# A change to a kernel

A Trainium2 kernel in Tile. Each change is traced through the code before it is run; then its result is given, and at the end why.

## The inputs

From the reference program:

~~~python
D_MODEL = 1024
BATCH = 1
SEQ = 512
DEPTH = 1
N_META = 16
GDN_HEADS = 8
GDN_DK = 128
GDN_DV = 128
CONV_WIDTH = 4
CHUNK = 64
ATT_HEADS = 8
ATT_KV_HEADS = 2
ATT_HD = 128
ATT_GROUP = ATT_HEADS // ATT_KV_HEADS
IDX_HEADS = 8
IDX_HD = 64
TOPK_MAX = 256
Q_BLOCK = 128
ROPE_THETA = 10000.0
D_FF = 4 * D_MODEL
EPS = 1e-6
GDN_QK_W = GDN_HEADS * GDN_DK
GDN_V_W = GDN_HEADS * GDN_DV
ATT_Q_W = ATT_HEADS * ATT_HD
ATT_KV_W = ATT_KV_HEADS * ATT_HD
SPLITS = (GDN_QK_W, GDN_QK_W, GDN_V_W, GDN_V_W, GDN_HEADS, GDN_HEADS,
          ATT_Q_W, ATT_KV_W, ATT_KV_W, IDX_HEADS * IDX_HD, IDX_HD, IDX_HEADS,
          D_MODEL, D_MODEL)
N_IN = sum(SPLITS)
kernel_name = "hybrid_gdn_dsa_gated_block"
_drawn_inputs = setup_inputs
def setup_inputs(seed: int = 0) -> dict:
    key = jax.random.key(seed)
    ks = jax.random.split(key, 20)
    f32 = jnp.float32
    def nrm(k, shape, scale):
        return jax.random.normal(k, shape, f32) * scale
    def gain(k, shape):
        return 1.0 + 0.02 * jax.random.normal(k, shape, f32)
    dt = jnp.exp(jax.random.uniform(ks[5], (DEPTH, GDN_HEADS), f32, math.log(1e-3), math.log(1e-1)))
    return {
        "x": jax.random.normal(ks[0], (BATCH, SEQ, D_MODEL), f32),
        "meta_tokens": nrm(ks[1], (N_META, D_MODEL), 1.0),
        "pre_mix_norm": gain(ks[2], (DEPTH, D_MODEL)),
        "w_in": nrm(ks[3], (DEPTH, D_MODEL, N_IN), D_MODEL ** -0.5),
        "conv_w": nrm(ks[4], (DEPTH, CONV_WIDTH, 2 * GDN_QK_W + GDN_V_W), CONV_WIDTH ** -0.5),
        "a_log": jnp.log(jax.random.uniform(ks[6], (DEPTH, GDN_HEADS), f32, 1.0, 16.0)),
        "dt_bias": jnp.log(jnp.expm1(dt)),
        "gdn_norm": gain(ks[7], (DEPTH, GDN_DV)),
        "w_branch_gdn": nrm(ks[8], (DEPTH, GDN_V_W, D_MODEL), GDN_V_W ** -0.5),
        "w_branch_dsa": nrm(ks[9], (DEPTH, ATT_Q_W, D_MODEL), ATT_Q_W ** -0.5),
        "w_out": nrm(ks[10], (DEPTH, D_MODEL, D_MODEL), D_MODEL ** -0.5),
        "post_mix_norm": gain(ks[11], (DEPTH, D_MODEL)),
        "pre_mlp_norm": gain(ks[12], (DEPTH, D_MODEL)),
        "w_up": nrm(ks[13], (DEPTH, D_MODEL, D_FF), D_MODEL ** -0.5),
        "w_down": nrm(ks[14], (DEPTH, D_FF, D_MODEL), D_FF ** -0.5),
        "post_mlp_norm": gain(ks[15], (DEPTH, D_MODEL)),
    }
def setup_inputs(seed=0):
    import zlib
    import numpy as np
    out = dict(_drawn_inputs(seed))
    spreads = {}
    factors = {'gdn_norm': 3.797, 'post_mix_norm': 3.79, 'pre_mlp_norm': 13.824, 'post_mlp_norm': 17.705}
    for name, (base, spread) in spreads.items():
        noise = np.random.default_rng([zlib.crc32(name.encode()), seed]).standard_normal(out[name].shape)
        drawn = base * np.exp(spread * noise) if base else spread * noise
        out[name] = __import__('jax').numpy.asarray(drawn.astype(out[name].dtype))
    for name, factor in factors.items():
        out[name] = (out[name] * factor).astype(out[name].dtype)
    return out
~~~

## The kernel

This version passes the check below. Parts that the changes do not touch are left out, as marked.

~~~python
import math
from contextlib import ExitStack
import numpy as np
import concourse.bass as bass
import concourse.tile as tile
from concourse import mybir
from concourse._compat import with_exitstack
F32 = mybir.dt.float32
F32R = mybir.dt.float32r
I32 = mybir.dt.int32
AF = mybir.ActivationFunctionType
ALU = mybir.AluOpType
AX = mybir.AxisListType
PSUM = bass.MemoryType.PSUM
DRAM = bass.MemoryType.DRAM
P = 128
D = 1024
KT = D // P
NM = 16
L = 512
T = NM + L
HT = T // 2
NH = 8
NT = L // P
DFF = 4096
EPS = 1e-6
BIG = 1e30
TOPK = 128
IDX_H = 8
IDX_D = 64
S4 = {"a": 4 * T, "b": 4 * L}
@with_exitstack
def hybrid_block(ctx: ExitStack, tc: tile.TileContext, io: dict, dbg=None):
    nc = tc.nc
    V, S, G, TE = nc.vector, nc.scalar, nc.gpsimd, nc.tensor
    def pool(name, bufs=1, stack=ctx, **kw):
        return stack.enter_context(tc.tile_pool(name=name, bufs=bufs, **kw))
    def f(ap):
        return ap.bitcast(F32)
    cst = pool("cst")
    wp = pool("wp")
    wk = pool("wk")
# ... lines 43 to 46 left out
    slots = pool("slots", stack=gctx)
    nctx = ExitStack()
    npool = pool("npool", stack=nctx, side="right")
    def ptile(name, p=None):
        return (p or pp).tile([P, 512], F32, tag="ps", name=name)
    def stile(name):
        return ptile(name, sp)
    def const(name, shape, dt=F32, tag=None):
        return cst.tile(shape, dt, tag=tag or name, name=name)
    ident = const("ident", [P, P])
    G.memset(ident, 0.0)
    G.affine_select(ident, ident, pattern=[[-1, P]], compare_op=ALU.not_equal, fill=1.0, base=0, channel_multiplier=1)
    tri1 = wk.tile([P, 2, P], F32, tag="tb", name="tri1", bufs=2)
# ... lines 60 to 73 left out
    def wload(src, n, name, spare=False):
        raw = wp.tile([P, 1024], F32, tag="raw", name=f"raw_{name}", bufs=2)
        nc.sync.dma_start(raw[:, :n], src)
        if spare:
            hi = wk.tile([P, 1024], F32R, tag="tb", name=f"hi_{name}", bufs=2)
            lo = cst.tile([P, 1024], F32R, tag="st", name=f"lo_{name}", bufs=2)
        else:
            hi, lo = (wp.tile([P, 1024], F32R, tag="hl", name=f"{x}_{name}", bufs=5) for x in ("hi", "lo"))
        S.copy(hi[:, :n], raw[:, :n])
        V.tensor_tensor(lo[:, :n], raw[:, :n], f(hi[:, :n]), ALU.subtract)
        return hi, lo
    def rsqrt(out, a, shape, tag):
        p, n = shape
        y, t, h = (wk.tile([P, 40], F32, tag=f"rs_{x}", name=f"{x}_{tag}")[:p, :n] for x in "yth")
# ... lines 88 to 97 left out
    def negabs(out, a):
        V.tensor_scalar(out.bitcast(I32), a.bitcast(I32), -(2**31), None, ALU.bitwise_or)
    def tokcols(t):
        return (0, NM) if t == 0 else (NM + (t - 1) * P, P)
    nhi = npool.tile([P, KT, T], F32R, name="nhi")
    nlo = npool.tile([P, KT, T], F32R, name="nlo")
    rb = const("rb", [P, T])
    sqs = wk.tile([P, T], F32, tag="ca", name="sqs", bufs=2)
    xr = slots.tile([P, KT, T], F32, tag="s1", name="xr")
    sq = [slots.tile([P, 4096], F32, tag=("s5", "s6")[x], name=f"sq{x}")[:, : 4 * T].rearrange("p (k t) -> p k t", t=T) for x in range(2)]
# ... lines 108 to 122 left out
    def token_scales():
# ... lines 124 to 133 left out
        def rows():
            pb, pc = stile("pb"), stile("pc")
            for t in range(5):
                c, n = tokcols(t)
                dg = wk.tile([P, P], F32, tag="cb", name=f"dg{t}", bufs=2)
                V.tensor_scalar(dg[:n, :n], ident[:n, :n], rn[:n, t : t + 1], None, ALU.mult)
                if t:
                    TE.matmul(pb[:, c - NM : c - NM + n], ones, dg, start=True, stop=True)
                else:
                    TE.matmul(pc[:, :n], ones[:n, :], dg[:n, :n], start=True, stop=True)
            S.copy(rb[:, :NM], pc[:, :NM])
            S.copy(rb[:, NM:], pb)
        return rn, rows
    marks, todo = [], []
    def later(keep=0, part=None):
        while len(todo) > keep:
            if part is None:
                todo.pop(0)()
            else:
                with tc.issue_after(marks[part].ins):
                    todo.pop(0)()
    def proj_a(w, name, moving=None, m=P, full=True):
        hi, lo = w
        mh, ml, base = moving if moving is not None else (nhi, nlo, 0 if full else NM)
        marks.clear()
        parts = [(ptile(f"pa_{name}_{i}"), c, HT) for i, c in enumerate((0, HT))] if full else [(ptile(f"pa_{name}"), 0, L)]
        for pt, c, n in parts:
            for k in range(KT):
                ws, ms = slice(k * m, (k + 1) * m), slice(base + c, base + c + n)
                TE.matmul(pt[:m, :n], hi[:, ws], mh[:, k, ms], start=(k == 0), stop=False)
                TE.matmul(pt[:m, :n], hi[:, ws], ml[:, k, ms], start=False, stop=False)
                mark = TE.matmul(pt[:m, :n], lo[:, ws], mh[:, k, ms], start=False, stop=(k == KT - 1))
                if k == KT - 1:
                    marks.append(mark)
        return parts
    misc = const("misc", [96, T])
    G.memset(misc[64:96, :], 0.0)
    for pt, c, n in proj_a(w_misc, "misc", m=88):
# ... lines 172 to 184 left out
    def small(name, n=5):
        return const(name, [P, n, NH])
# ... lines 187 to 224 left out
    gts = wk.tile([32, P + NM], F32, tag="cb", name="gts", bufs=2)
    V.tensor_copy(gts[:, 0:P], gtp[:32, 0:P])
    V.tensor_copy(gts[:NH, P : P + NM], gtp[:NH, P : P + NM])
    gcd = dr.tile([32, P], F32, name="gcd")
    gcdm = dr.tile([NH, NM], F32, name="gcdm")
    G.dma_start(gcd, gts[:, 0:P])
    G.dma_start(gcdm, gts[:NH, P : P + NM])
    E = slots.tile([P, 32, P], F32, tag="s2", name="E")
    for h in range(NH):
        G.dma_start(E[:, 4 * h : 4 * h + 4, :], gcd.rearrange("(o j h) c -> h o j c", o=1, h=NH)[h].broadcast_to([P, NT, P]))
    zsp = cst.tile([P, 1024], F32, tag="st", name="zsp", bufs=2)[:NM]
# ... lines 236 to 239 left out
    def decay_abs(h):
        e = E[:, 4 * h : 4 * h + 4, :]
        V.tensor_tensor(e, e, gc[:, 1:5, h : h + 1].to_broadcast([P, NT, P]), ALU.subtract)
        negabs(e, e)
# ... lines 244 to 246 left out
    def conv(g, c0, parts_of, out, name, wide=False):
        if wide:
            both = wk.tile([P, 2, T], F32, tag="tb", name=f"cb_{name}", bufs=2)
            cv, y = both[:, 0, :], both[:, 1, : T - c0]
        else:
            cv = wk.tile([P, T], F32, tag="cv", name=f"cv_{name}", bufs=2)
            y = wk.tile([P, T], F32, tag="y", name=f"cy_{name}", bufs=2)[:, : T - c0]
        for pt, c, n in parts_of:
# ... lines 255 to 263 left out
    kT = slots.tile([P, NH, T], F32, tag="s1", name="kT")
# ... lines 265 to 268 left out
    LD = 4 * (32 * P + 32)
    ld = [dr.tile([16, LD], F32, name=f"ld{x}") for x in range(2)]
    lam = slots.tile([P, 4096], F32, tag="s6", name="lam")
    lhs = slots.tile([P, 32, P], F32, tag="s3", name="lhs")
    lt = lam[:, 0:1024].rearrange("p (r s) -> p r s", s=32)
    XL = lam[:, 1024:3072].rearrange("p (i c) -> p i c", c=64)
    L1 = lam[:, 3072:4096].rearrange("p (i c) -> p i c", c=32)
    def keys(h):
        w = wload(io["w_k"][h], 1024, f"k{h}")
        parts = proj_a(w, f"k{h}")
        later(1, 0)
        sq = conv(8 + h, 0, parts, kT[:, h, :], f"k{h}", wide=h % 4 > 1)
        S.activation(sq, kT[:, h, :], AF.Square)
        todo.append(lambda: key_norms(h, sq))
    def key_norms(h, sq):
        ps = stile(f"kss{h}")
        for t in range(5):
            c, n = tokcols(t)
            TE.matmul(ps[:n, t : t + 1], sq[:, c : c + n], one, start=True, stop=True)
        x = h // 4
        S.copy(ssk[:, x, 1:5, h % 4], ps[:, 1:5])
        S.copy(ssk[:NM, x, 0, h % 4 : h % 4 + 1], ps[:NM, 0:1])
# ... lines 291 to 327 left out
    def products_lead():
        gpm = stile("gpm")
        for h in range(NH):
            TE.matmul(gpm[:NM, h * NM : (h + 1) * NM], kT[:, h, 0:NM], kT[:, h, 0:NM], start=True, stop=True)
        for h in range(NH):
            V.scalar_tensor_tensor(Lmm[:, h, :], gpm[:NM, h * NM : (h + 1) * NM], a1[:NM, 0, h : h + 1], Em[:, h, :], ALU.mult, ALU.mult)
    xd = dr.tile([2, 4, 16, 32, 32], F32, name="xd")
    yd = dr.tile([2, 4, 16, 32, 32], F32, name="yd")
    lm_ = dr.tile([NH, NM, NM], F32, name="lm_")
    ym_ = dr.tile([NH, NM, NM], F32, name="ym_")
    def substitute(nlane, n, lt, x, tmp):
        G.memset(x, 0.0)
        G.memset(x.rearrange("p a b -> p (a b)")[:, 0 : n * n : n + 1], 1.0)
        for s in range(n - 1):
            a, b = n - 1 - s, s + 1
            tv = tmp[:, : a * b].rearrange("p (a b) -> p a b", b=b)
            V.tensor_tensor(tv, lt[:, s + 1 :, s : s + 1].to_broadcast([nlane, a, b]), x[:, s : s + 1, :b].to_broadcast([nlane, a, b]), ALU.mult)
            V.tensor_tensor(x[:, s + 1 :, :b], x[:, s + 1 :, :b], tv, ALU.subtract)
            yield
        V.tensor_copy(tmp.rearrange("p (a b) -> p a b", b=n), x.rearrange("p a b -> p b a"))
    Ym = const("Ym", [NM, NH, NM])
    Y = [slots.tile([P, S4[x]], F32, tag=f"s4{x}", name=f"Y{x}")[:, :2048].rearrange("p (i c) -> p i c", c=P) for x in "ab"]
    def inverse():
        lx, ltmp = (wk.tile([P, 1024], F32, tag="tb", name=f"sub{x}", bufs=2) for x in range(2))
# ... lines 352 to 375 left out
    def advance(n):
        for _ in range(n):
            next(inv, None)
    vb = slots.tile([P, 32, P], F32, tag="s5", name="vb")
    vbm = cst.tile([NM, NH, P], F32, tag="st", name="vbm", bufs=2)
    for h in range(NH):
        w = wload(io["w_v"][h], 1024, f"v{h}")
        parts = proj_a(w, f"v{h}")
# ... lines 384 to 391 left out
        def value_rows(h=h, vT=vT):
            ps, pm = stile(f"vtp{h}"), stile(f"vtm{h}")
            for j in range(NT):
                TE.transpose(ps[:, j * P : (j + 1) * P], vT[:, NM + j * P : NM + (j + 1) * P], ident)
            TE.transpose(pm[:NM, 0:P], vT[:, 0:NM], ident)
            for j in range(NT):
                S.mul(vb[:, 4 * h + j, :], ps[:, j * P : (j + 1) * P], a2[:, 1 + j, h : h + 1])
            S.mul(vbm[:, h, :], pm[:NM, 0:P], a2[:NM, 0, h : h + 1])
        todo.append(value_rows)
    qT = slots.tile([P, NH, L], F32, tag="s3", name="qT")
# ... lines 402 to 405 left out
        parts = proj_a(w, f"q{h}")
# ... lines 407 to 409 left out
        def scores(h=h, q=q, sq=sq):
            ps = stile(f"qss{h}")
            for j in range(NT):
                TE.matmul(ps[:, j : j + 1], sq[:, j * P : (j + 1) * P], one, start=True, stop=True)
            S.copy(ssq[:, :, h], ps[:, 0:NT])
            pa = stile(f"qk{h}")
            for j in range(NT):
                c = j * P
                TE.matmul(pa[:, c : c + P], kT[:, h, NM + c : NM + c + P], q[:, c : c + P], start=True, stop=True)
            e = E[:, 4 * h : 4 * h + 4, :]
            V.tensor_tensor(e, pa.rearrange("p (j c) -> p j c", c=P), e, ALU.mult)
# ... lines 421 to 428 left out
    V.scalar_tensor_tensor(rqq, rq, 1.0 / P, rq, ALU.mult, ALU.mult)
    def rows_part(pt, pairs, lhs, t, cs, first=True, last=True):
        for i, (c, (hi, lo)) in enumerate(pairs):
            for kk in range(2):
                lh, ll = lhs(2 * c + kk, t)
                whi, wlo = (a.rearrange("p (k d) -> p k d", k=2)[:, kk, cs] for a in (hi, lo))
                beg, end = first and i + kk == 0, last and i == len(pairs) - 1 and kk == 1
                TE.matmul(pt, lh, whi, start=beg, stop=False)
                TE.matmul(pt, lh, wlo, start=False, stop=False)
                TE.matmul(pt, ll, whi, start=False, stop=end)
    def proj_half(src, name, lhs, evac):
        pts = [stile(f"{name}{t}") for t in range(4)]
        for c in range(4):
            w = wload(src[c], 1024, f"{name}{c}")
            for t in range(NT):
                rows_part(pts[t], [(c, w)], lhs, t, slice(0, 512), c == 0, c == 3)
        for t in range(NT):
            evac(pts[t], t)
    def proj_rows(src, name, lhs, evac, done, more=lambda t: None, tail=0):
        proj_half(src[0], f"{name}a", lhs, lambda pt, t: evac(pt, t, 0, 512, 0))
        ws = [(c, wload(src[1, c], 1024, f"{name}b{c}", spare=c < 2)) for c in range(4)]
# ... lines 450 to 462 left out
    zn = slots.tile([P, NT, D], F32, tag="s6", name="zn")
    def z_products():
        for hf in range(4):
            ws = [wload(io["w_z"][hf, c], 1024, f"z{hf}{c}") for c in range(2)]
            for t in range(NT):
# ... lines 468 to 476 left out
                zg = wk.tile([P, T], F32, tag=("y", "cv")[t % 2], name=f"zg{hf}{t}", bufs=2)[:, :256]
# ... lines 478 to 485 left out
    def fill(n):
        nonlocal filled
        for _ in range(n):
            filled = next(zgen, filled)
    def behind():
        return tc.issue_after(filled.ins) if filled is not None else ExitStack()
    fill(4)
    Mt = wk.tile([P, 1024], F32, tag="tb", name="Mt", bufs=2)
    for half in range(2):
        pm, py = stile(f"pm{half}"), stile(f"py{half}")
# ... lines 496 to 516 left out
    for qd in range(4):
        pm, py = stile(f"pm2{qd}"), stile(f"py2{qd}")
        M2 = wk.tile([64, 512], F32, tag="tb", name=f"M2{qd}", bufs=2)
# ... lines 520 to 525 left out
        with behind():
            for i in range(8):
                e = qd * 8 + i
                TE.matmul(py[:64, 64 * i : 64 * i + 64], XL[0:64, e, :], M2[:, 64 * i : 64 * i + 64], start=True, stop=True)
        fill(0)
        S.mul(Y[qd // 2][0:64, qd % 2 * 8 : qd % 2 * 8 + 8, 64:128], py[:64, :].rearrange("p (a b) -> p a b", b=64), -1.0)
    fill(99)
    def ktok(cols, n, col, h0, name):
        ps = stile(f"ktp{name}")
        for i in range(4):
            TE.transpose(ps[:n, i * P : (i + 1) * P], kT[:, h0 + i, cols], ident)
        kt = wk.tile([P, 512], F32, tag="cc", name=f"kt{name}", bufs=2)[:n].rearrange("p (a b) -> p a b", b=P)
        V.tensor_tensor(kt, ps[:n].rearrange("p (a b) -> p a b", b=P), kts[:n, col, h0 : h0 + 4].rearrange("p (a o) -> p a o", o=1).to_broadcast([n, 4, P]), ALU.mult)
        return kt
    def hs(i):
        return slice(i * P, (i + 1) * P)
    def recurrence():
        st = cst.tile([P, NH, P], F32, tag="st", name="st_m", bufs=2)
        grp = (0, 4)
        kt = [ktok(slice(0, NM), NM, 0, h0, f"m{h0}") for h0 in grp]
        for a, h0 in enumerate(grp):
            pw, pu = stile(f"pwm{h0}"), stile(f"pum{h0}")
            for i in range(4):
                TE.matmul(pw[:NM, hs(i)], Ym[:, h0 + i, :], vbm[:, h0 + i, :], start=True, stop=True)
            wsb = wk.tile([P, 512], F32, tag="cb", name=f"wm{h0}", bufs=2)[:NM]
            S.copy(wsb, pw[:NM, :])
            for i in range(4):
                TE.matmul(pu[:, hs(i)], kt[a][:, i, :], wsb[:, hs(i)], start=True, stop=True)
            S.copy(st[:, h0 : h0 + 4, :].rearrange("p a b -> p (a b)"), pu)
        for j in range(NT):
            last = j == NT - 1
            c = slice(NM + j * P, NM + (j + 1) * P)
            st2 = None if last else cst.tile([P, NH, P], F32, tag="st", name=f"st_{j}", bufs=2)
            sso = wk.tile([P, NH], F32, tag="sso", name=f"sso{j}", bufs=2)
            osb = wk.tile([P, NH, P], F32, tag="tb", name=f"osb{j}", bufs=2)
            pk, R, pw, wsb, kt = {}, {}, {}, {}, {}
            for h0 in grp:
                pk[h0] = stile(f"pk{j}{h0}")
                for i in range(4):
                    TE.matmul(pk[h0][:, hs(i)], kT[:, h0 + i, c], st[:, h0 + i, :], start=True, stop=True)
            for h0 in grp:
                R[h0] = wk.tile([P, 512], F32, tag="ca", name=f"R{j}{h0}", bufs=2)
                for i in range(4):
                    h = h0 + i
                    V.scalar_tensor_tensor(R[h0][:, hs(i)], pk[h0][:, hs(i)], a3[:, 1 + j, h : h + 1], vb[:, 4 * h + j, :], ALU.mult, ALU.add)
            for h0 in grp:
                pq = stile(f"pq{j}{h0}")
                for i in range(4):
                    TE.matmul(pq[:, hs(i)], qT[:, h0 + i, j * P : (j + 1) * P], st[:, h0 + i, :], start=True, stop=True)
                for i in range(4):
                    S.mul(osb[:, h0 + i, :], pq[:, hs(i)], egc[:, 1 + j, h0 + i : h0 + i + 1])
            for h0 in grp:
                pw[h0] = stile(f"pw{j}{h0}")
                for i in range(4):
                    TE.matmul(pw[h0][:, hs(i)], Y[h0 // 4][:, 4 * i + j, :], R[h0][:, hs(i)], start=True, stop=True)
                wsb[h0] = wk.tile([P, 512], F32, tag="cb", name=f"w{j}{h0}", bufs=2)
                S.copy(wsb[h0], pw[h0])
            if not last:
                kt = [ktok(c, P, 1 + j, h0, f"{j}{h0}") for h0 in grp]
                for a, h0 in enumerate(grp):
                    pu = stile(f"pu{j}{h0}")
                    for i in range(4):
                        TE.matmul(pu[:, hs(i)], kt[a][:, i, :], wsb[h0][:, hs(i)], start=True, stop=True)
                    for i in range(4):
                        h = h0 + i
                        V.scalar_tensor_tensor(st2[:, h, :], st[:, h, :], egl[:, 1 + j, h : h + 1], pu[:, hs(i)], ALU.mult, ALU.add)
            for h0 in grp:
                po = stile(f"po{j}{h0}")
                for i in range(4):
                    TE.matmul(po[:, hs(i)], E[:, 4 * (h0 + i) + j, :], wsb[h0][:, hs(i)], start=True, stop=True)
                o = osb[:, h0 : h0 + 4, :].rearrange("p a b -> p (a b)")
                V.tensor_tensor(o, po, o, ALU.add)
                sq = R[h0]
                S.activation(sq, o, AF.Square)
                V.tensor_reduce(sso[:, h0 : h0 + 4], sq.rearrange("p (a b) -> p a b", b=P), AX.X, ALU.add)
            st = st2
            V.tensor_tensor(sso, sso, rqq[:, j, :], ALU.mult)
            V.tensor_scalar(sso, sso, EPS, None, ALU.add)
            ro = wk.tile([P, NH], F32, tag="ro", name=f"ro{j}", bufs=2)
            rsqrt(ro, sso, (P, 8), f"o{j}")
            V.tensor_tensor(ro, ro, rq[:, j, :], ALU.mult)
            for h in range(NH):
                z = zn[:, j, hs(h)]
                V.scalar_tensor_tensor(z, osb[:, h, :], ro[:, h : h + 1], z, ALU.mult, ALU.mult)
    with tc.high_priority(offset=600):
        recurrence()
    if dbg:
        dbg("y", zn)
    def split(hi, lo, src):
        S.copy(hi, src)
        V.tensor_tensor(lo, src, f(hi), ALU.subtract)
    def rope_tables(name):
        tb = wk.tile([P, 2, T], F32, tag="tb", name=f"tb_{name}", bufs=2)
        nc.sync.dma_start(tb, io[name])
        for i in range(2):
            V.tensor_tensor(tb[:, i, :], tb[:, i, :], rb, ALU.mult)
        return tb
    def rope(parts, tb, half, base, out, name, np_=P):
        for pt, c, n in parts:
            u = wk.tile([P, T], F32, tag="y", name=f"ru_{name}{c}", bufs=2)
            b = base + c
            for s in range(0, np_, half):
                d = s ^ half
                S.copy(u[d : d + half, :n], pt[s : s + half, :n])
            V.tensor_tensor(u[:np_, :n], u[:np_, :n], tb[:np_, 1, b : b + n], ALU.mult)
            o = out[:np_, c : c + n]
            V.tensor_tensor(o, pt[:np_, :n], tb[:np_, 0, b : b + n], ALU.mult)
            V.tensor_tensor(o, o, u[:np_, :n], ALU.add)
    tbi = rope_tables("rope_i")
    ik = cst.tile([P, 2, T], F32R, tag="st", name="ik", bufs=2)
    ikr = wk.tile([P, T], F32, tag="cv", name="ikr", bufs=2)
    rope([(misc, 0, T)], tbi, 32, 0, ikr, "ik", np_=64)
    for o in (0, 64):
        S.copy(ik[o : o + 64, 0, :], ikr[:64, :])
    for o in (0, 64):
        V.tensor_tensor(ik[o : o + 64, 1, :], ikr[:64, :], f(ik[0:64, 0, :]), ALU.subtract)
    iq = slots.tile([P, 8, L], F32R, tag="s3", name="iq")
    def index_queries(m):
        w = wload(io["w_iq"][m], 1024, f"iq{m}")
        r = wk.tile([P, T], F32, tag="cv", name=f"iqr{m}", bufs=2)[:, :L]
        rope(proj_a(w, f"iq{m}", full=False), tbi, 32, NM, r, f"iq{m}")
        for x in range(2):
            a, b = slice(64 * x, 64 * x + 64), slice(64 - 64 * x, 128 - 64 * x)
            S.copy(iq[a, 2 * m + x, :], r[a])
            V.tensor_tensor(iq[b, 2 * m + x, :], r[a], f(iq[a, 2 * m + x, :]), ALU.subtract)
    wi = small("wi", NT)
    V.tensor_scalar(wi, sc[:, 1:5, 16:24], float(IDX_H * IDX_D) ** -0.5, None, ALU.mult)
    nks = [NM + (i + 1) * P for i in range(NT)]
    offs = [sum(nks[:i]) for i in range(NT)]
    ak = slots.tile([P, S4["a"]], F32R, tag="s4a", name="ak").rearrange("p (x g t) -> p x g t", x=2, g=2)
    mask = slots.tile([P, S4["b"]], F32, tag="s4b", name="mask")[:, : sum(nks)]
    def index_scores(i):
        nk = nks[i]
        parts = [(0, nk)] if nk <= 512 else [(0, nk // 2), (nk // 2, nk // 2)]
        acc = mask[:, offs[i] : offs[i] + nk]
        for h in range(IDX_H):
            rows = slice(64 * (h % 2), 64 * (h % 2) + 64)
            qs = slice(i * P, (i + 1) * P)
            r = wk.tile([P, T], F32, tag="ca", name=f"ir{i}{h}", bufs=2)[:, :nk]
            for o, n in parts:
                ps = stile(f"is{i}{h}{o}")
                TE.matmul(ps[:, :n], iq[:, h, qs], ik[:, 0, o : o + n], start=True, stop=False)
                TE.matmul(ps[:, :n], iq[rows, h, qs], ik[rows, 1, o : o + n], start=False, stop=True)
                S.activation(r[:, o : o + n], ps[:, :n], AF.Relu)
            if h == 0:
                V.tensor_scalar(acc, r, wi[:, i, 0:1], None, ALU.mult)
            else:
                V.scalar_tensor_tensor(acc, r, wi[:, i, h : h + 1], acc, ALU.mult, ALU.add)
        if dbg:
            dbg(f"acc{i}", acc)
        tail = acc[:, nk - P : nk]
        G.affine_select(tail, tail, pattern=[[-1, P]], compare_op=ALU.is_ge, fill=-BIG, base=0, channel_multiplier=1)
    def gate(wname, m, out):
        w = wload(io[wname][m], 1024, f"{wname}{m}")
        ((pt, _, _),) = proj_a(w, f"{wname}{m}", full=False)
        V.tensor_tensor(out, pt, rb[:, NM:], ALU.mult)
        S.activation(out, out, AF.Tanh, scale=0.5)
    yhi = slots.tile([P, NH, L], F32R, tag="s1", name="yhi")
    ylo = slots.tile([P, NH, L], F32R, tag="s2", name="ylo")
    mg = slots.tile([P, KT, L], F32, tag="s5", name="mg")
    def gdn_rows():
        for h in range(NH):
            ps = stile(f"yt{h}")
            for j in range(NT):
                TE.transpose(ps[:, j * P : (j + 1) * P], zn[:, j, h * P : (h + 1) * P], ident)
            split(yhi[:, h, :], ylo[:, h, :], ps)
    def gate_a(m):
        gate("w_ga", m, mg[:, m, :])
    def branch_a(m):
        w = wload(io["w_bg"][m], 1024, f"bg{m}")
        ((pt, _, _),) = proj_a(w, f"bg{m}", moving=(yhi, ylo, 0), full=False)
        V.scalar_tensor_tensor(mg[:, m, :], mg[:, m, :], 1.0, pt, ALU.add, ALU.mult)
    steps = {"q": index_queries, "s": index_scores, "a": gate_a, "b": branch_a, "Y": lambda _: gdn_rows()}
    for x in (
        "q0 q1 q2 q3 Y s0 s1 a0 b0 s2 a1 b1 a2 b2 s3 a3 b3 a4 b4 a5 b5 a6 b6 a7 b7"
    ).split():
        steps[x[0]](int(x[1:] or 0))
    if dbg:
        dbg("mg", mg)
    tba = rope_tables("rope_a")
    av = [cst.tile([P, 5, 256], F32R, tag="st", name=f"av{x}", bufs=2) for x in range(2)]
    V.memset(misc, 0.0)
    S.copy(av[0][0:96, 4, :], misc[:, 0:256])
    for g in range(2):
        w = wload(io["w_ak"][g], 1024, f"ak{g}")
        r = wk.tile([P, T], F32, tag="cv", name=f"akr{g}", bufs=2)
        rope(proj_a(w, f"ak{g}"), tba, 64, 0, r, f"ak{g}")
        split(ak[:, 0, g, :], ak[:, 1, g, :], r)
    for g in range(2):
        w = wload(io["w_av"][g], 1024, f"av{g}")
        vT = wk.tile([P, T], F32, tag="cv", name=f"avT{g}", bufs=2)
        for pt, c, n in proj_a(w, f"av{g}"):
            V.tensor_tensor(vT[:, c : c + n], pt[:, :n], rb[:, c : c + n], ALU.mult)
        ps, pm = stile(f"avp{g}"), stile(f"avm{g}")
        for t in range(4):
            TE.transpose(ps[:, t * P : (t + 1) * P], vT[:, NM + t * P : NM + (t + 1) * P], ident)
        TE.transpose(pm[:NM, 0:P], vT[:, 0:NM], ident)
        gs = slice(g * P, (g + 1) * P)
        split(av[0][:, 0:4, gs], av[1][:, 0:4, gs], ps.rearrange("p (a b) -> p a b", b=P))
        S.copy(av[0][0:NM, 4, gs], pm[:NM, 0:P])
        S.copy(av[0][32 : 32 + NM, 4, gs], pm[:NM, 0:P])
        V.tensor_tensor(av[0][64 : 64 + NM, 4, gs], pm[:NM, 0:P], f(av[0][0:NM, 4, gs]), ALU.subtract)
    aq = []
    def queries(g, r_):
        if r_ == 0:
            aq.append(slots.tile([P, 2, 4, L], F32R, tag=("s6", "s3")[g], name=f"aq{g}"))
        a = aq[g]
        w = wload(io["w_aq"][4 * g + r_], 1024, f"aq{g}{r_}")
        r = wk.tile([P, T], F32, tag="cv", name=f"aqr{g}{r_}", bufs=2)[:, :L]
        rope(proj_a(w, f"aq{g}{r_}", full=False), tba, 64, NM, r, f"aq{g}{r_}")
        split(a[:, 0, r_, :], a[:, 1, r_, :], r)
    for r_ in range(4):
        queries(0, r_)
    for i in range(NT):
        nk = nks[i]
        mk = mask[:, offs[i] : offs[i] + nk]
        m8 = wk.tile([P, 8], F32, tag="m8", name=f"m8{i}", bufs=2)
        if i == 0:
            rev = wk.tile([P, 512], F32, tag="cc", name="rev", bufs=2)[:, :nk]
            V.tensor_scalar(rev, mk[:, ::-1], -1.0, None, ALU.mult)
            for _ in range((nk - TOPK) // 8):
                V.max(m8, rev)
                V.match_replace(rev, m8, rev, -3.0e38)
            V.tensor_scalar(rev, rev, -3.0e38, -BIG, ALU.is_equal, ALU.mult)
            head = rev[:, 0:P]
            G.affine_select(head, head, pattern=[[1, P]], compare_op=ALU.is_ge, fill=-BIG, base=1 - P, channel_multiplier=1)
            V.tensor_copy(mk, rev[:, ::-1])
        else:
            for _ in range(TOPK // 8):
                V.max(m8, mk)
                V.match_replace(mk, m8, mk, -3.0e38)
            V.tensor_scalar(mk, mk, -3.0e38, -BIG, ALU.not_equal, ALU.mult)
    if dbg:
        dbg("mask", mask)
    lms = slots.tile([P, 2, 4, T], F32, tag="s1", name="lms")
    scale = float(P) ** -0.5
    def softmax(g, i):
        nk = nks[i]
        parts = [(0, nk)] if nk <= 512 else [(0, nk // 2), (nk // 2, nk // 2)]
        qs = slice(i * P, (i + 1) * P)
        a = aq[g]
        lm = lms[:, i % 2, :, :nk]
        mx = wk.tile([P, 3, 4], F32, tag="mx", name=f"mx{i}{g}", bufs=2)
        for r_ in range(4):
            init = -3.0e38
            for pi, (o, n) in enumerate(parts):
                ps = stile(f"as{i}{g}{r_}{o}")
                TE.matmul(ps[:, :n], a[:, 0, r_, qs], ak[:, 0, g, o : o + n], start=True, stop=False)
                TE.matmul(ps[:, :n], a[:, 0, r_, qs], ak[:, 1, g, o : o + n], start=False, stop=False)
                TE.matmul(ps[:, :n], a[:, 1, r_, qs], ak[:, 0, g, o : o + n], start=False, stop=True)
                m_ = mx[:, pi, r_ : r_ + 1]
                V.tensor_tensor_reduce(
                    out=lm[:, r_, o : o + n], in0=ps[:, :n], in1=mask[:, offs[i] + o : offs[i] + o + n],
                    scale=1.0, scalar=init, op0=ALU.add, op1=ALU.max, accum_out=m_,
                )
                init = m_
        nm, sm, rs = (wk.tile([P, 4], F32, tag=x, name=f"{x}{i}{g}", bufs=2) for x in ("nm", "sm", "rs"))
        V.tensor_scalar(nm, mx[:, len(parts) - 1, :], -scale, None, ALU.mult)
        for r_ in range(4):
            S.activation(lm[:, r_, :], lm[:, r_, :], AF.Exp, bias=nm[:, r_ : r_ + 1], scale=scale, accum_out=sm[:, r_ : r_ + 1])
        V.reciprocal(rs, sm)
        for r_ in range(4):
            V.tensor_scalar(lm[:, r_, :], lm[:, r_, :], rs[:, r_ : r_ + 1], None, ALU.mult)
        return lm
    def values(g, i, lm):
        a, nk = aq[g], nks[i]
        qs = slice(i * P, (i + 1) * P)
        po = stile(f"ao{i}{g}")
        for t in range(i + 2):
            c, n = (NM + t * P, P) if t <= i else (0, NM)
            ps = stile(f"apt{i}{g}{t}")
            for r_ in range(4):
                TE.transpose(ps[:n, r_ * P : (r_ + 1) * P], lm[:, r_, c : c + n], ident)
            if n == NM:
                pm = pm3[i % 2]
                S.copy(pm[0:NM], ps[:NM])
                S.copy(pm[64 : 64 + NM], ps[:NM])
                V.tensor_tensor(pm[32 : 32 + NM], ps[:NM], f(pm[0:NM]), ALU.subtract)
                TE.matmul(po, av[0][0:96, 4, g * P : (g + 1) * P], pm, start=False, stop=True)
                continue
            ph = wk.tile([P, 512], F32R, tag="ca", name=f"ph{i}{g}{t}", bufs=2)
            pl = wk.tile([P, 512], F32R, tag="cb", name=f"pl{i}{g}{t}", bufs=2)
            split(ph[:n], pl[:n], ps[:n])
            vh, vl = (av[x][:n, t, g * P : (g + 1) * P] for x in range(2))
            TE.matmul(po, vh, ph[:n], start=(t == 0), stop=False)
            TE.matmul(po, vh, pl[:n], start=False, stop=False)
            TE.matmul(po, vl, ph[:n], start=False, stop=False)
        split(a[:, 0, :, qs], a[:, 1, :, qs], po.rearrange("p (a b) -> p a b", b=P))
    pm3 = [wk.tile([P, 512], F32R, tag="cc", name=f"pm3{x}", bufs=2)[0:96, :] for x in range(2)]
    for x in range(2):
        S.copy(pm3[x], misc[:, 0:512])
    sgb = slots.tile([P, KT, L], F32, tag="s2", name="sgb")
    dense = [lambda r_=r_: queries(1, r_) for r_ in range(4)] + [lambda m=m: gate("w_gb", m, sgb[:, m, :]) for m in range(KT)]
    pend = None
    for n in range(2 * NT):
        for _ in range((2,0,1,1,2,1,1,1)[n]):
            dense.pop(0)()
        g, i = n // NT, n % NT
        lm = softmax(g, i)
        if pend is not None:
            values(*pend)
        pend = (g, i, lm)
    values(*pend)
    for x in dense:
        x()
    nctx.close()
    mctx = ExitStack()
    mp = pool("mp", stack=mctx, side="right", reuse_waits="tile")
    if dbg:
        for g in range(2):
            dbg(f"o{g}", aq[g])
    mhi = slots.tile([P, KT, L], F32R, tag="s1", name="mhi")
    mlo_ = [slots.tile([P, S4[x]], F32R, tag=f"s4{x}", name=f"mlo{x}")[:, :2048].rearrange("p (k t) -> p k t", t=L) for x in "ab"]
    mlo = [mlo_[k // 4][:, k % 4, :] for k in range(KT)]
    for m in range(KT):
        w = wload(io["w_bd"][m], 1024, f"bd{m}")
        hi, lo = w
        pt = ptile(f"bd{m}")
        for k in range(KT):
            oh, ol = (aq[k // 4][:, x, k % 4, :] for x in range(2))
            ws = slice(k * P, (k + 1) * P)
            TE.matmul(pt, hi[:, ws], oh, start=(k == 0), stop=False)
            TE.matmul(pt, hi[:, ws], ol, start=False, stop=False)
            TE.matmul(pt, lo[:, ws], oh, start=False, stop=(k == KT - 1))
        tm = wk.tile([P, T], F32, tag="y", name=f"tm{m}", bufs=2)[:, :L]
        V.scalar_tensor_tensor(tm, sgb[:, m, :], 1.0, pt, ALU.add, ALU.mult)
        V.tensor_tensor(tm, tm, mg[:, m, :], ALU.add)
        split(mhi[:, m, :], mlo[m], tm)
    h2 = slots.tile([P, NT, D], F32, tag="s3", name="h2")
    n2h = mp.tile([P, KT, L], F32R, name="n2h")
    n2l = mp.tile([P, KT, L], F32R, name="n2l")
    gx = slots.tile([P, 4, D], F32, tag="s5", name="gx")
    gpost = gx[:, 0, :]
    G.dma_start(gpost, io["post_mix_norm"].broadcast_to([P, D]))
    gmT = const("gmT", [P, KT])
    G.dma_start(gmT, io["pre_mlpT"])
    rmlp = const("rmlp", [P, NT])
    rmd = const("rmd", [P, NT])
    xs = slots.tile([P, NT, D], F32, tag="s6", name="xs")
    nc.sync.dma_start(xs, io["x"].rearrange("(t p) d -> p t d", p=P))
    ss2 = const("ss2", [P, NT, 4])
    last_n2 = None
    def rms(out, a, t, sc_, name):
        v = wk.tile([P, 1], F32, tag="rv", name=f"rv_{name}", bufs=2)
        if a.shape[-1] > 1:
            V.reduce_sum(v, a, axis=AX.X)
            a = v
        V.tensor_scalar(v, a, sc_, EPS, ALU.mult, ALU.add)
        rsqrt(out, v, (P, 1), name)
    def mix_done(t, n):
        r1 = wk.tile([P, 1], F32, tag="r1", name=f"r1{t}", bufs=2)
        rms(r1, ss2[:, t, :n], t, 0.25 / D, f"mix{t}")
        V.tensor_scalar(r1, r1, 0.5, None, ALU.mult)
        for b in range(2):
            x = slice(512 * b, 512 * b + 512)
            V.scalar_tensor_tensor(h2[:, t, x], h2[:, t, x], r1, xs[:, t, x], ALU.mult, ALU.add)
    def mix_more(t):
        nonlocal last_n2
        ts = slice(t * P, (t + 1) * P)
        for b in range(2):
            ps = stile(f"n2t{t}{b}")
            for k in range(4):
                kk = 4 * b + k
                TE.transpose(ps[:, k * P : (k + 1) * P], h2[:, t, kk * P : (kk + 1) * P], ident)
            for k in range(4):
                kk = 4 * b + k
                last_n2 = S.activation(n2h[:, kk, ts], ps[:, k * P : (k + 1) * P], AF.Copy, scale=gmT[:, kk : kk + 1])
                V.scalar_tensor_tensor(n2l[:, kk, ts], ps[:, k * P : (k + 1) * P], gmT[:, kk : kk + 1], f(n2h[:, kk, ts]), ALU.mult, ALU.subtract)
    def mlp_scale(t):
        s1 = wk.tile([P, 1], F32, tag="s1", name=f"s1{t}", bufs=2)
        S.activation(gx[:, 2 + t % 2, :], h2[:, t, :], AF.Square, accum_out=s1)
        rms(rmlp[:, t : t + 1], s1, t, 1.0 / D, f"n2{t}")
        V.tensor_tensor(rmlp[:, t : t + 1], rmlp[:, t : t + 1], rmlp[:, t : t + 1], ALU.mult)
        V.tensor_scalar(rmd[:, t : t + 1], rmlp[:, t : t + 1], rmlp[:, t : t + 1], 1.0 / D, ALU.mult, ALU.mult)
    def o_evac(pt, t, c0, n, i):
        cs = slice(c0, c0 + n)
        V.tensor_tensor(h2[:, t, cs], pt, gpost[:, cs], ALU.mult)
        jk = wk.tile([P, T], F32, tag="ca", name=f"jk{i}{t}", bufs=2)[:, :n]
        S.activation(jk, pt, AF.Square, accum_out=ss2[:, t, i : i + 1])
    proj_rows(io["w_out"], "o", lambda k, t: (mhi[:, k, t * P : (t + 1) * P], mlo[k][:, t * P : (t + 1) * P]), o_evac, mix_done, mix_more)
    if dbg:
        dbg("h2", h2); dbg("n2h", n2h)
    with tc.issue_after(last_n2.ins):
        for t in range(NT):
            mlp_scale(t)
    gfin = [wk.tile([P, 512], F32, tag="cc", name=f"gfin{x}", bufs=2) for x in range(2)]
    for x in range(2):
        G.dma_start(gfin[x], io["post_mlp_norm"][:, 512 * x : 512 * x + 512].broadcast_to([P, 512]))
    acc_ = [slots.tile([P, S4[x]], F32, tag=f"s4{x}", name=f"macc{x}")[:, :2048].rearrange("p (t d) -> p t d", d=D) for x in "ab"]
    acc = [acc_[t // 2][:, t % 2, :] for t in range(NT)]
    ss3 = const("ss3", [P, NT, 4])
    NG = DFF // 1024
    us = {}
    def up_tile(g, i, w, c0, n):
        uh, ul = us[g]
        nm = f"up{g}{i}{c0}"
        hi, lo = w
        pt = ptile(nm)[:, :n]
        ms = slice(c0, c0 + n)
        for k in range(KT):
            ws = slice(k * P, (k + 1) * P)
            TE.matmul(pt, hi[:, ws], n2h[:, k, ms], start=(k == 0), stop=False)
            TE.matmul(pt, hi[:, ws], n2l[:, k, ms], start=False, stop=False)
            TE.matmul(pt, lo[:, ws], n2h[:, k, ms], start=False, stop=(k == KT - 1))
        r = wk.tile([P, T], F32, tag="cv", name=f"r{nm}", bufs=2)[:, :n]
        S.activation(r, pt, AF.Relu)
        u = wk.tile([P, T], F32, tag="y", name=f"u{nm}", bufs=2)[:, :n]
        V.tensor_tensor(u, r, r, ALU.mult)
        split(uh[:, i, ms], ul[:, i, ms], u)
    def up(g):
        uh = slots.tile([P, 8, L], F32R, tag=("s2", "s6")[g % 2], name=f"uh{g}")
        ul = slots.tile([P, 8, L], F32R, tag=("s1", "s5")[g % 2], name=f"ul{g}")
        us[g] = (uh, ul)
        first = 4 if g == 0 else 0
        ws = [wload(io["w_up"][8 * g + i], 1024, f"up{g}{i}", spare=i % 2 == 1) for i in range(first)]
        for c0 in (0, 256):
            for i in range(first):
                up_tile(g, i, ws[i], c0, 256)
        for i in range(first, 8):
            up_tile(g, i, wload(io["w_up"][8 * g + i], 1024, f"up{g}{i}"), 0, L)
    def down(g):
        uh, ul = us[g]
        last = g == NG - 1
        def d_evac(pt, t, c0, n, i):
            cs = slice(c0, c0 + n)
            a = acc[t][:, cs]
            if g == 0:
                S.copy(a, pt)
            else:
                V.tensor_tensor(a, a, pt, ALU.add)
            if last:
                jk = wk.tile([P, T], F32, tag="ca", name=f"jd{i}{t}", bufs=2)[:, :n]
                if c0 + n == D and t == NT - 1:
                    V.tensor_tensor_reduce(out=jk, in0=a, in1=a, scale=1.0, scalar=0.0, op0=ALU.mult, op1=ALU.add, accum_out=ss3[:, t, i : i + 1])
                else:
                    S.activation(jk, a, AF.Square, accum_out=ss3[:, t, i : i + 1])
                G.tensor_tensor(a, a, gfin[c0 // 512][:, c0 % 512 : c0 % 512 + n], ALU.mult)
        def out(t, n):
            r3 = wk.tile([P, 1], F32, tag="r1", name=f"r3{t}", bufs=2)
            rms(r3, ss3[:, t, :n], t, rmd[:, t : t + 1], f"fin{t}")
            V.tensor_tensor(r3, r3, rmlp[:, t : t + 1], ALU.mult)
            for x in (slice(0, 512), slice(512, 1024)) if t < NT - 1 else (slice(0, 512), slice(512, 768), slice(768, 1024)):
                o = acc[t][:, x]
                V.scalar_tensor_tensor(o, o, r3, h2[:, t, x], ALU.mult, ALU.add)
                nc.sync.dma_start(io["out"][t * P : (t + 1) * P, x], o)
        def lhs(k, t):
            return uh[:, k, t * P : (t + 1) * P], ul[:, k, t * P : (t + 1) * P]
        if last:
            proj_rows(io["w_down"][g], f"d{g}", lhs, d_evac, out, tail=1)
        else:
            for hf in range(2):
                proj_half(io["w_down"][g][hf], f"d{g}{hf}", lhs, lambda pt, t: d_evac(pt, t, 512 * hf, 512, 0))
    up(0)
    for g in range(NG):
# ... lines 980 to 984 left out
def layout(x, meta_tokens, pre_mix_norm, w_in, conv_w, a_log, dt_bias, gdn_norm, w_branch_gdn, w_branch_dsa, w_out,
           post_mix_norm, pre_mlp_norm, w_up, w_down, post_mlp_norm):
    def cols(w, c0, n, width=P):
        k = w.shape[0] // P
        a = np.asarray(w)[:, c0 : c0 + n * width].reshape(k, P, n, width)
        return a.transpose(2, 1, 0, 3).reshape(n, P, k * width)
    w = np.asarray(w_in)[0]
    h = np.concatenate([np.asarray(meta_tokens), np.asarray(x)[0]], axis=0)
    o = {
        "hT": h.T.reshape(KT, P, T).transpose(1, 0, 2),
        "x": np.asarray(x)[0],
        "preT": np.asarray(pre_mix_norm)[0].reshape(KT, P).T,
        "convT": np.asarray(conv_w)[0].reshape(4, 24, P).transpose(2, 1, 0),
        "a_log": a_log, "dt_bias": dt_bias,
# ... lines 999 to 1001 left out
    def quarters(w):
        a = np.asarray(w).reshape(2, 4, P, 4, 256)
        return a.transpose(3, 0, 2, 1, 4).reshape(4, 2, P, 1024)
    def rows(w):
        a = np.asarray(w).reshape(-1, 4, 2, P, 2, 512)
        return a.transpose(0, 4, 1, 3, 2, 5).reshape(-1, 2, 4, P, 1024)
    def table(dim):
        e = (-(np.arange(0, dim, 2, dtype=np.float32)) / np.float32(dim)).astype(np.float64)
        inv = (10000.0**e).astype(np.float32)
        ang = np.arange(T, dtype=np.float32)[None, :] * inv[:, None]
        c, s = np.cos(ang), np.sin(ang)
        r = P // dim
        return np.stack([np.tile(np.concatenate([c, c]), (r, 1)), np.tile(np.concatenate([-s, s]), (r, 1))], axis=1).astype(np.float32)
    o.update({
        "rope_a": table(128), "rope_i": table(64),
        "gdn_norm": gdn_norm, "post_mix_norm": post_mix_norm, "pre_mlpT": np.asarray(pre_mlp_norm)[0].reshape(KT, P).T, "post_mlp_norm": post_mlp_norm,
        "w_z": quarters(w[:, 3072:4096]), "w_aq": cols(w, 4112, 8), "w_ak": cols(w, 5136, 2), "w_av": cols(w, 5392, 2),
        "w_iq": cols(w, 5648, 4), "w_ga": cols(w, 6232, 8), "w_gb": cols(w, 7256, 8),
        "w_bg": cols(np.asarray(w_branch_gdn)[0], 0, 8), "w_bd": cols(np.asarray(w_branch_dsa)[0], 0, 8),
        "w_out": rows(np.asarray(w_out)[0])[0], "w_up": cols(np.asarray(w_up)[0], 0, 32),
        "w_down": rows(np.asarray(w_down)[0]),
    })
    return {k: np.ascontiguousarray(v) for k, v in o.items()}
OUT = "out"
def kernel(**inputs):
    import concourse.bacc as bacc
    from concourse.bass_utils import run_bass_kernel_spmd
    arrays = layout(**inputs)
    nc = bacc.Bacc("TRN2", target_bir_lowering=False, num_devices=1)
    io = {k: nc.dram_tensor(k, a.shape, mybir.dt.from_np(a.dtype), kind="ExternalInput").ap() for k, a in arrays.items()}
    io[OUT] = nc.dram_tensor(OUT, (L, D), F32, kind="ExternalOutput").ap()
    with tile.TileContext(nc) as tc:
        hybrid_block(tc, io)
    r = run_bass_kernel_spmd(nc, [arrays], core_ids=[0])
    return r.results[0][OUT].reshape(1, L, D)
~~~

## The check

Each version is built for the chip and then run in the instruction-level simulator with its race detector on. The run must end, and the outputs must be finite and agree with the reference within bounds. A version can fail by a data race, a semaphore race, a deadlock, NaN or inf, wrong values, a read of memory that it has not written, or a refusal by the build. The simulator fills memory that was never written with NaN and refuses most reads of bytes that still belong to an earlier tile. Tile gives a tile its slot at its first write; tiles of one tag take their slots in the order in which the code first writes them, while other ready work may be reordered; a deadlock over slots is found when the kernel is built. The race detector takes semaphore waits and drains, with what follows from them, as order. Queue order serves between TensorE's matmuls and transposes, except in the row-tile case below; on another engine it does not order a compute instruction's write after an earlier compute instruction's read, whatever the distance. It also counts as data races, when nothing orders them, two engines on one PSUM bank and 32-partition quadrant, reads included; two matmuls from different row tiles of one tiling mode into one bank and quadrant; and two Pool instructions in which different Q7 cores both read or both write the same 16 partitions, the cores being counted from each operand's start partition. A wait on an engine's compute instruction covers its earlier compute instructions. Most reads of SBUF or PSUM bytes last written under another tensor's name are refused, padding included.

## Change 1, to the kernel above

~~~diff
--- before.py
+++ after.py
@@ -729,10 +729,12 @@
     def queries(g, r_):
         if r_ == 0:
             aq.append(slots.tile([P, 2, 4, L], F32R, tag=("s6", "s3")[g], name=f"aq{g}"))
+        w = wload(io["w_aq"][4 * g + r_], 1024, f"aq{g}{r_}")
+        query_done(g, r_, proj_a(w, f"aq{g}{r_}", full=False))
+    def query_done(g, r_, parts):
         a = aq[g]
-        w = wload(io["w_aq"][4 * g + r_], 1024, f"aq{g}{r_}")
         r = wk.tile([P, T], F32, tag="cv", name=f"aqr{g}{r_}", bufs=2)[:, :L]
-        rope(proj_a(w, f"aq{g}{r_}", full=False), tba, 64, NM, r, f"aq{g}{r_}")
+        rope(parts, tba, 64, NM, r, f"aq{g}{r_}")
         split(a[:, 0, r_, :], a[:, 1, r_, :], r)
     for r_ in range(4):
         queries(0, r_)
@@ -759,6 +761,36 @@
         dbg("mask", mask)
     lms = slots.tile([P, 2, 4, T], F32, tag="s1", name="lms")
     scale = float(P) ** -0.5
+    pm3 = [wk.tile([P, 512], F32R, tag="cc", name=f"pm3{x}", bufs=2)[0:96, :] for x in range(2)]
+    for x in range(2):
+        S.copy(pm3[x], misc[:, 0:512])
+    sgb = slots.tile([P, KT, L], F32, tag="s2", name="sgb")
+    aq.append(slots.tile([P, 2, 4, L], F32R, tag="s3", name="aq1"))
+    def dense_products():
+        for x in range(12):
+            src = io["w_aq"][4 + x] if x < 4 else io["w_gb"][x - 4]
+            hi, lo = wload(src, 1024, f"dense{x}")
+            pt = ptile(f"pa_dense{x}")
+            for k in range(KT):
+                ws = slice(k * P, (k + 1) * P)
+                TE.matmul(pt, hi[:, ws], nhi[:, k, NM:], start=(k == 0), stop=False)
+                TE.matmul(pt, hi[:, ws], nlo[:, k, NM:], start=False, stop=False)
+                mm = TE.matmul(pt, lo[:, ws], nhi[:, k, NM:], start=False, stop=(k == KT - 1))
+                if k % 2 == 2 - 1 and k < KT - 1:
+                    yield mm
+            if x < 4:
+                query_done(1, x, [(pt, 0, L)])
+            else:
+                s_ = sgb[:, x - 4, :]
+                V.tensor_tensor(s_, pt, rb[:, NM:], ALU.mult)
+                S.activation(s_, s_, AF.Tanh, scale=0.5)
+            yield mm
+    dense, passed = dense_products(), None
+    def dense_piece():
+        nonlocal passed
+        passed = next(dense, passed)
+    def after_piece():
+        return tc.issue_after(passed.ins) if passed is not None else ExitStack()
     def softmax(g, i):
         nk = nks[i]
         parts = [(0, nk)] if nk <= 512 else [(0, nk // 2), (nk // 2, nk // 2)]
@@ -767,18 +799,21 @@
         lm = lms[:, i % 2, :, :nk]
         mx = wk.tile([P, 3, 4], F32, tag="mx", name=f"mx{i}{g}", bufs=2)
         for r_ in range(4):
-            init = -3.0e38
-            for pi, (o, n) in enumerate(parts):
-                ps = stile(f"as{i}{g}{r_}{o}")
-                TE.matmul(ps[:, :n], a[:, 0, r_, qs], ak[:, 0, g, o : o + n], start=True, stop=False)
-                TE.matmul(ps[:, :n], a[:, 0, r_, qs], ak[:, 1, g, o : o + n], start=False, stop=False)
-                TE.matmul(ps[:, :n], a[:, 1, r_, qs], ak[:, 0, g, o : o + n], start=False, stop=True)
-                m_ = mx[:, pi, r_ : r_ + 1]
-                V.tensor_tensor_reduce(
-                    out=lm[:, r_, o : o + n], in0=ps[:, :n], in1=mask[:, offs[i] + o : offs[i] + o + n],
-                    scale=1.0, scalar=init, op0=ALU.add, op1=ALU.max, accum_out=m_,
-                )
-                init = m_
+            with after_piece():
+                init = -3.0e38
+                for pi, (o, n) in enumerate(parts):
+                    ps = stile(f"as{i}{g}{r_}{o}")
+                    TE.matmul(ps[:, :n], a[:, 0, r_, qs], ak[:, 0, g, o : o + n], start=True, stop=False)
+                    TE.matmul(ps[:, :n], a[:, 0, r_, qs], ak[:, 1, g, o : o + n], start=False, stop=False)
+                    TE.matmul(ps[:, :n], a[:, 1, r_, qs], ak[:, 0, g, o : o + n], start=False, stop=True)
+                    m_ = mx[:, pi, r_ : r_ + 1]
+                    V.tensor_tensor_reduce(
+                        out=lm[:, r_, o : o + n], in0=ps[:, :n], in1=mask[:, offs[i] + o : offs[i] + o + n],
+                        scale=1.0, scalar=init, op0=ALU.add, op1=ALU.max, accum_out=m_,
+                    )
+                    init = m_
+            if r_ in (3,):
+                dense_piece()
         nm, sm, rs = (wk.tile([P, 4], F32, tag=x, name=f"{x}{i}{g}", bufs=2) for x in ("nm", "sm", "rs"))
         V.tensor_scalar(nm, mx[:, len(parts) - 1, :], -scale, None, ALU.mult)
         for r_ in range(4):
@@ -787,47 +822,52 @@
         for r_ in range(4):
             V.tensor_scalar(lm[:, r_, :], lm[:, r_, :], rs[:, r_ : r_ + 1], None, ALU.mult)
         return lm
+    def weigh(g, po, t, ph, pl):
+        gs = slice(g * P, (g + 1) * P)
+        if pl is None:
+            TE.matmul(po, av[0][0:96, 4, gs], ph, start=False, stop=True)
+        else:
+            TE.matmul(po, av[0][:, t, gs], ph, start=(t == 0), stop=False)
+            TE.matmul(po, av[0][:, t, gs], pl, start=False, stop=False)
+            TE.matmul(po, av[1][:, t, gs], ph, start=False, stop=False)
     def values(g, i, lm):
         a, nk = aq[g], nks[i]
         qs = slice(i * P, (i + 1) * P)
         po = stile(f"ao{i}{g}")
+        held = None
         for t in range(i + 2):
             c, n = (NM + t * P, P) if t <= i else (0, NM)
             ps = stile(f"apt{i}{g}{t}")
-            for r_ in range(4):
-                TE.transpose(ps[:n, r_ * P : (r_ + 1) * P], lm[:, r_, c : c + n], ident)
+            with after_piece():
+                for r_ in range(4):
+                    TE.transpose(ps[:n, r_ * P : (r_ + 1) * P], lm[:, r_, c : c + n], ident)
+                if held is not None:
+                    weigh(g, po, *held)
+            dense_piece()
             if n == NM:
                 pm = pm3[i % 2]
                 S.copy(pm[0:NM], ps[:NM])
                 S.copy(pm[64 : 64 + NM], ps[:NM])
                 V.tensor_tensor(pm[32 : 32 + NM], ps[:NM], f(pm[0:NM]), ALU.subtract)
-                TE.matmul(po, av[0][0:96, 4, g * P : (g + 1) * P], pm, start=False, stop=True)
-                continue
-            ph = wk.tile([P, 512], F32R, tag="ca", name=f"ph{i}{g}{t}", bufs=2)
-            pl = wk.tile([P, 512], F32R, tag="cb", name=f"pl{i}{g}{t}", bufs=2)
-            split(ph[:n], pl[:n], ps[:n])
-            vh, vl = (av[x][:n, t, g * P : (g + 1) * P] for x in range(2))
-            TE.matmul(po, vh, ph[:n], start=(t == 0), stop=False)
-            TE.matmul(po, vh, pl[:n], start=False, stop=False)
-            TE.matmul(po, vl, ph[:n], start=False, stop=False)
+                held = t, pm, None
+            else:
+                ph = wk.tile([P, 512], F32R, tag="ca", name=f"ph{i}{g}{t}", bufs=2)
+                pl = wk.tile([P, 512], F32R, tag="cb", name=f"pl{i}{g}{t}", bufs=2)
+                split(ph, pl, ps)
+                held = t, ph, pl
+        with after_piece():
+            weigh(g, po, *held)
         split(a[:, 0, :, qs], a[:, 1, :, qs], po.rearrange("p (a b) -> p a b", b=P))
-    pm3 = [wk.tile([P, 512], F32R, tag="cc", name=f"pm3{x}", bufs=2)[0:96, :] for x in range(2)]
-    for x in range(2):
-        S.copy(pm3[x], misc[:, 0:512])
-    sgb = slots.tile([P, KT, L], F32, tag="s2", name="sgb")
-    dense = [lambda r_=r_: queries(1, r_) for r_ in range(4)] + [lambda m=m: gate("w_gb", m, sgb[:, m, :]) for m in range(KT)]
     pend = None
     for n in range(2 * NT):
-        for _ in range((2,0,1,1,2,1,1,1)[n]):
-            dense.pop(0)()
         g, i = n // NT, n % NT
         lm = softmax(g, i)
         if pend is not None:
             values(*pend)
         pend = (g, i, lm)
     values(*pend)
-    for x in dense:
-        x()
+    for _ in dense:
+        pass
     nctx.close()
     mctx = ExitStack()
     mp = pool("mp", stack=mctx, side="right", reuse_waits="tile")
~~~

### Trace

1. The diff, hunk by hunk.
 - `queries` splits: `wload` and `proj_a` stay, and the rope plus `split` move to `query_done(g, r_, parts)`, which uses `aq[g]` and tag "cv".
 - `pm3` (tag "cc", 2 slots), `sgb` (tag "s2") and now `aq1` (tag "s3", `[P, 2, 4, L]`) are created before `softmax`.
 - `dense_products` is a generator over 12 weights with PSUM tiles `pa_dense{x}`. `dense_piece` advances it and `after_piece` gives an ordering block behind `passed`.
 - `softmax` puts its score matmuls inside `after_piece()` and calls `dense_piece()` after `r_ == 3`.
 - `values` delays each product by one trip through `held` and `weigh`, with a `dense_piece()` per `t`.
 - The main loop loses the `(2,0,1,1,2,1,1,1)[n]` pops, and a final `for _ in dense` drains the remainder.

2. `queries(0, r_)` for `r_` 0..3. `aq.append` runs at `r_ == 0`, then `query_done(0, r_, ...)` reads `aq[0]`. Its operands match the former ones: `parts` is one tuple `(pt, 0, 512)`, with base `NM`. The later `aq.append(... name="aq1")` becomes index 1, and `queries(1, ...)` is no longer called anywhere, so no second `aq1` arises. This hunk holds.

3. Slots of the moved tiles. `sgb` takes s2 after `ylo`, whose last readers are the `branch_a` matmuls, all earlier in the step list. `aq1` takes s3 after `iq`, read last in `index_scores`. Both tiles are 16 KiB per partition: 8·512·4 bytes. `pm3` takes the two "cc" slots after `rev`, which is used only at `i == 0` of the mask loop, and its fill reads `misc`, zeroed by `V.memset(misc, 0.0)` and 96 partitions high. Does anything else claim "cc" while `pm3` lives? The next is `gfin`, after the attention loop. Settled.

4. The generator's pieces. Within one `x`, k runs 0..7, and the condition `k % 2 == 2 - 1 and k < KT - 1` is true at k = 1, 3, 5. After k = 7 the tail (`query_done(1, x, ...)` for x < 4, else the `sgb` write) runs, and then the last `yield mm`. So each `x` costs 4 pieces, 48 in all. The first piece of x = 0 issues k = 0, 1 only. `aq1` row 0 is written during piece 4, row 1 during piece 8, row 2 during piece 12, row 3 during piece 16.

5. The accumulation across pieces. `start` is set at k = 0 only and `stop` at k = 7, into one `pt` of tag "ps" in `pp`. Other matmuls between the pieces go to `stile` tiles in `sp`. Can a `start` of theirs clear the bits of `pt`? The Trainium skill page on PSUM states that `first_mm` clears bits over the whole bank in the written quadrants, so separate banks are needed. Each `[P, 512]` F32 tile fills 2 KiB, one full bank, and two live tiles never share one. The group survives interruption.

6. `weigh` and the delay. At trip t the transposes go into `ps`, then `weigh` consumes `held` of t − 1, then `ph`/`pl` of t are written. For i = 3: t = 0 writes ph0, t = 1 consumes ph0 then writes ph1, and so on; t = 4 has n = 16, consumes ph3, then sets `held = t, pm, None`; the final `weigh` uses `pl is None` and stops the group. Two "ca" and two "cb" slots cover this. `start=(t == 0)` uses the held t, so the group opens on its first product. The full-height `split(ph, pl, ps)` is legal, because that branch has n = 128 and all partitions of `ps` were written. The order is sound. The `sp` slot count lies in the left-out lines, so a shortage there cannot be formed.

7. `after_piece` edges. Once a piece has run, `passed` is always a matmul already traced, and `issue_after` adds edges only for instructions on its engine, TensorE. Each edge points from an earlier to a later instruction in code order, so it alone forms no cycle. When the generator is exhausted, `next(dense, passed)` returns the default, which is harmless.

8. `pm` writes for n = 16: partitions 0..15, 64..79 and 32..47 of `pm3[i % 2]`; the other partitions of the 96 keep the zeros from `S.copy(pm3[x], misc[:, 0:512])`. The matmul reads all 96. Every byte has a writer under that name.

9. Does group 1's query data exist when `softmax(1, 0)` reads it? The former loop popped 2, 0, 1, 1 closures before n = 0..3, which is four, all of `queries(1, 0..3)`, before n = 4 began. The new supply has to be counted in pieces.
 - n = 0: `softmax(0, 0)` one piece, `pend` is None. Total 1.
 - n = 1: `softmax(0, 1)` one; `values(0, 0)` runs t in range(2), two. Total 4.
 - n = 2: `softmax` one; `values(0, 1)` three. Total 8.
 - n = 3: `softmax` one; `values(0, 2)` four. Total 13.
 - n = 4: `softmax(1, 0)` is called before `values(0, 3)`.

10. At that call 13 pieces have been issued: rows 0, 1, 2 of `aq1` are complete (pieces 4, 8, 12), and x = 3 has reached only k = 1. The score loop runs `r_` = 0, 1, 2, 3 with `a = aq[1]`, and its own `dense_piece()` comes only after `r_ == 3`, giving piece 14. So `TE.matmul(ps[:, :n], a[:, 0, r_, qs], ...)` at `r_ == 3` reads `aq1[:, 0, 3, 0:128]`, and the third matmul reads `aq1[:, 1, 3, 0:128]`. Their only first writer is `query_done(1, 3, ...)` in piece 16, which is traced later, inside `values(0, 3)`.

11. Can the scheduler repair this? Dependencies are drawn from the traced order: a read traced before the write gets a write-after-read edge, which makes the write wait for the read. The read therefore runs first on every schedule. What do those bytes hold? `aq1` took the s3 slot of `iq`, and row 3 of `aq1` lies in the same 16 KiB, last written by `index_queries` under `iq`. Nothing named `aq1` has written them, since `split(a[:, 0, r_, :], a[:, 1, r_, :], r)` covers only the row `r_`.

12. Remaining places, briefly. Later group-1 trips come after piece 16: n = 4 goes on through `values(0, 3)` with five pieces, total 19. Outside the generator, `sgb` rows are read only after the closing drain. Total calls are 8 + 28 = 36, and the drain issues the last 12 pieces. `nctx.close()` follows the drain, so the readers of `nhi`/`nlo` are all traced before it.

13. Weighing. The read of `aq1` row 3 in `softmax(1, 0)` precedes its write by three pieces, is fixed by the trace order, and meets bytes last written as `iq`. No other place showed a fault in the printed lines. The forecast is a refused read of data still belonging to another tile, met before any wrong value could reach the output.

Verdict before the run: it reads memory that it has not written, or goes out of bounds (chance of passing: 3 in 100).

### Result

The version read memory that it had not written, or went out of bounds.

~~~text
RuntimeError: Attempt to read data for sbuf tensor aq1_5357 (id: 459) accessed memory that's potentially conflicting with
  - iq_3788 (line 642, id: 299)
~~~

## Trying a fix

Step 10 found this fault: `aq1_5357` is the tile created in tag "s3", and `iq_3788` (line 642, id 299) is that slot's previous tile. A repair must issue pieces 14 to 16 before `softmax(1, 0)` is traced, so that `query_done(1, 3, ...)` writes row 3 first.

~~~diff
--- before.py
+++ after.py
@@ -862,4 +862,7 @@
     for n in range(2 * NT):
         g, i = n // NT, n % NT
+        if n == NT:
+            for _ in range(3):
+                dense_piece()
         lm = softmax(g, i)
         if pend is not None:
~~~

Thirteen pieces precede n = 4, so three more reach piece 16, and all four rows of `aq1` have their writers traced before the scores read them. The calls become 39 of 48, and the closing drain issues the other nine. The scores then wait for row 3, whose rope needs only "y" and "cv" slots and whose matmuls use `pp`, so no cycle appears. The main risk is the `sp` slot count, which is not printed and which the first fault may have hidden. Chance of passing: 88 in 100.

The patched version passed the check.

The run shows no second fault behind the first and that the `sp` slots suffice; the patched version was not run on a chip. The first fault could not have hidden a deadlock over the `sp` slots of change 1: such a deadlock is found at the build, and change 1 was built before the simulator refused its read. Only the patched order was still untried there. The patch cures the fault, giving up the spread of three pieces, now issued together. "A repair must issue pieces 14 to 16 before `softmax(1, 0)`" is too strict: before its `r_ == 3` matmuls is enough, so the `if r_ in (3,):` test is another place to mend.

## Why change 1 failed

Two rules decide it: Tile draws dependencies in trace order, and the simulator refuses most reads of bytes that still belong to an earlier tile, this matmul's read of `aq1` included. Before the change, the pops `(2,0,1,1,...)` ran whole `queries(1, r_)` calls, all four before n = 4, so every row was written first. A chip would be harmed too (not run): the first block of the fourth head of group 1 would be scored with index queries.

The trace in hindsight. Steps 9 and 10 decided it, and they hold. The patched version adds three calls to the 36 of step 12: 16 pieces stand before `softmax(1, 0)`, 22 after `values(0, 3)`, 39 after the loop, and 9 are left to the drain. Step 6 left the `sp` slot count to unprinted lines; the completed build of change 1 already shows no deadlock there, and the passing run shows none with the patch. The trace named no second fault, and none showed.

To carry over. When whole producer calls in a schedule become generator pieces, count the pieces issued before each read and compare that count with the piece that writes the row being read.
